# A change to a kernel

A Trainium2 kernel in Tile. Each change is traced through the code before it is run; then its result is given, and at the end why.

## The inputs

From the reference program:

~~~python
D_MODEL = 1024
BATCH = 1
SEQ = 512
DEPTH = 2
RW_HEADS = 8
RW_HEAD_DIM = 64
RW_WIDTH = RW_HEADS * RW_HEAD_DIM
RW_DECAY_RANK = 64
RW_ICLR_RANK = 64
RW_GATE_RANK = 128
RW_COLS = 3 * RW_WIDTH + RW_DECAY_RANK + RW_ICLR_RANK + RW_GATE_RANK
RW_GN_EPS = 64e-5
RET_HEADS = 4
RET_QK_DIM = 64
RET_V_DIM = 128
RET_QK_WIDTH = RET_HEADS * RET_QK_DIM
RET_V_WIDTH = RET_HEADS * RET_V_DIM
RET_COLS = 2 * RET_QK_WIDTH + 2 * RET_V_WIDTH
RET_CHUNK = 128
ROPE_BASE = 10000.0
SG_GROUPS = 4
SG_CHUNK = 128
SG_WIDTH = 512
SG_GROUP_DIM = SG_WIDTH // SG_GROUPS
SG_COLS = 2 * SG_WIDTH
N_BRANCH = 3
BRANCH_WIDTH = 512
GATE_COLS = N_BRANCH * D_MODEL
IN_COLS = RW_COLS + RET_COLS + SG_COLS + GATE_COLS
D_FF = 2816
CONV_WIDTH = 3
EPS = 1e-6
kernel_name = "hybrid_rwkv7_retention_sgu_gated_merge"
~~~

The reference program's inputs, by name, type and shape:

~~~text
x: float32 [1, 512, 1024]
norm1_g: float32 [2, 1024]
w_in: float32 [2, 1024, 7424]
rw_mu: float32 [2, 1792]
rw_w0: float32 [2, 512]
rw_w_up: float32 [2, 64, 512]
rw_a0: float32 [2, 512]
rw_a_up: float32 [2, 64, 512]
rw_g_up: float32 [2, 128, 512]
rw_k_k: float32 [2, 512]
rw_k_a: float32 [2, 512]
rw_r_k: float32 [2, 8, 64]
rw_lnx_g: float32 [2, 8, 64]
rw_lnx_b: float32 [2, 8, 64]
sg_ln_g: float32 [2, 512]
sg_ln_b: float32 [2, 512]
sg_w_s: float32 [2, 4, 128, 128]
sg_b: float32 [2, 4, 128]
w_branch: float32 [2, 3, 512, 1024]
w_out: float32 [2, 1024, 1024]
norm2_g: float32 [2, 1024]
ffn_w_up: float32 [2, 1024, 5632]
ffn_conv_w: float32 [2, 3, 5632]
ffn_conv_b: float32 [2, 5632]
ffn_w_down: float32 [2, 2816, 1024]
final_g: float32 [1024]
~~~

## The kernel

This version passes the check below. Parts that the changes do not touch are left out, as marked.

~~~python
import math
from contextlib import ExitStack, nullcontext, suppress
import numpy as np
import concourse.bass as bass
from concourse import mybir
F32 = mybir.dt.float32
F32R = mybir.dt.float32r
AF = mybir.ActivationFunctionType
ALU = mybir.AluOpType
AX = mybir.AxisListType
ADD, SUB, MUL, POW, MAX = ALU.add, ALU.subtract, ALU.mult, ALU.pow, ALU.max
L = 2
D = 1024
S = 512
NC = 4
NFF = 22
DFF = 2816
RWC, RETC, SGC = 1792, 1536, 1024
NU, NR, NFP = 31, 16, 39
FILL = (16, 2, 2)
NRAW = 3
AHEAD = {None: 2, "r": 3, "f": 3, "u": 5}
EXP_HALF = math.exp(-0.5)
PC = {}
_o = 0
for _n, _w in (("n1", 8), ("mu", 14), ("kk", 4), ("ka", 4), ("a0", 4), ("w0", 4), ("rk", 4), ("lg", 4), ("lb", 4),
               ("n2", 8), ("cw0", 44), ("cw1", 44), ("cw2", 44), ("cb", 44), ("fg", 8)):
    PC[_n] = _o
    _o += _w
NPC = _o
CC = {}
_o = 0
for _n, _w in (("ident", 128), ("le", 128), ("bones", 128), ("ones", 1), ("bones2", 2), ("rmask", 512), ("kdec", 4), ("rdec", 2), ("mhalf", 32)):
    CC[_n] = _o
    _o += _w
NCC = _o
class Emit:
    def __init__(self, ctx, tc, a, plan=None):
# ... lines 39 to 42 left out
        tp = lambda n, b, **k: ctx.enter_context(tc.tile_pool(name=n, bufs=b, **k))
        self.cp = tp("cp", 1)
        self.wp = tp("wp", 2)
        self.up = tp("up", NU)
        self.rg = tp("rg", NR)
        self.sp = tp("sp", 2)
        self.pa = tp("pa", 4, space=bass.MemoryType.PSUM)
        self.ps = tp("ps", 4, space=bass.MemoryType.PSUM)
        self.dp = tp("dp", 1, space=bass.MemoryType.DRAM)
        self.cnt = 0
    def nm(self, s):
        self.cnt += 1
        return f"{s}_{self.cnt}"
    def u(self, shape=(128, 512), dt=F32, n="u"):
        return self.up.tile(list(shape), dt, name=self.nm(n), tag="u")
    def acc(self, shape=(128, 512)):
        return self.pa.tile(list(shape), F32, name=self.nm("acc"), tag="acc")
    def sm(self, shape=(128, 512)):
        return self.ps.tile(list(shape), F32, name=self.nm("sm"), tag="sm")
    def small(self, shape, n="s", bufs=None):
        kw = {} if bufs is None else {"bufs": bufs}
        return self.sp.tile(list(shape), F32, name=self.nm(n), tag=n, **kw)
    def rw(self, shape, n, bufs):
        return self.rwp.tile(list(shape), F32, name=self.nm(n), tag=n, bufs=bufs)
    def r(self, shape=(128, 512), dt=F32, n="r"):
        return self.rg.tile(list(shape), dt, name=self.nm(n), tag="r")
    def unit(self, name, l, i, c0, n=512):
        at = len(self.used)
        self.used.append((name, l, i, c0, n, self.pool))
        if self.plan is None:
            self.load(self.used[at])
            self.part(self.used[at])
            return self.parts.pop()
        assert self.plan[at] == self.used[at]
        while self.npart < len(self.plan):
            u = self.plan[self.npart]
            if self.npart > at and (self.npart - at > AHEAD[u[5]] or u[5] == "f" and self.fp is None):
                break
            while self.nraw < min(self.npart + NRAW, len(self.plan)):
                self.load(self.plan[self.nraw])
            self.part(u)
        return self.parts.pop(0)
    def load(self, u):
        name, l, i, c0, n, _ = u
        raw = self.wp.tile([128, 512], F32, name=self.nm("wr"), tag="wr", bufs=NRAW)
        with self.tc.high_priority():
            self.nc.sync.dma_start(raw[:, :n], self.a[name][l, i][:, c0:c0 + n])
        self.raws.append(raw)
        self.nraw += 1
    def part(self, u):
        raw, n, pool = self.raws.pop(0), u[4], u[5]
        if pool is None:
            hi, lo = [self.wp.tile([128, 512], F32R, name=self.nm(t), tag=t, bufs=3) for t in ("wh", "wl")]
        else:
            hi, lo = [{"f": self.f, "r": self.r, "u": self.u}[pool](dt=F32R, n=t) for t in ("sh", "sl")]
        with self.tc.high_priority() if pool is None else nullcontext():
            self.nc.scalar.copy(hi[:, :n], raw[:, :n])
            self.nc.vector.tensor_tensor(lo[:, :n], raw[:, :n], hi[:, :n], op=SUB)
        self.parts.append((hi, lo))
        self.npart += 1
    def split(self, src, al=None):
        al = al or self.u
        hi, lo = al(dt=F32R, n="hi"), al(dt=F32R, n="lo")
        self.nc.scalar.copy(hi, src)
        self.nc.vector.tensor_tensor(lo, src, hi, op=SUB)
        return hi, lo
    def mm3(self, ps, w, x, start, stop):
        (wh, wl), (xh, xl) = w, x
        mm = self.nc.tensor.matmul
        mm(ps, wh, xl, start=start, stop=False)
        mm(ps, wh, xh, start=False, stop=False)
        mm(ps, wl, xh, start=False, stop=stop)
    def matF(self, ps, w, xs):
        for _ in self.matFg(ps, w, xs):
            pass
    def matFg(self, ps, w, xs):
        K = len(xs)
        for k0 in range(0, K, 4):
            nk = min(4, K - k0)
            hi, lo = self.unit(*w[:3], w[3] + k0 * 128, nk * 128)
            for j in range(nk):
                k = k0 + j
                sl = slice(j * 128, j * 128 + 128)
                self.mm3(ps, (hi[:, sl], lo[:, sl]), xs[k], k == 0, k == K - 1)
            yield
    def colF(self, l, idx):
        ps = self.acc()
        self.matF(ps, ("wall", l, idx, 0), self.h)
        return ps
    def supK(self, l, idx):
        pss = [self.acc() for _ in range(NC)]
        for k in range(8):
            w = self.unit("wall", l, idx + k // 2, k % 2 * 512)
            xh, xl = self.h[k]
            for c in range(NC):
                cs = slice(c * 128, c * 128 + 128)
                self.mm3(pss[c], (xh[:, cs], xl[:, cs]), w, k == 0, k == 7)
            yield
        return pss
    def supT(self, l, idx):
        w = [self.unit("wall", l, idx + k // 2, k % 2 * 512) for k in range(8)]
        for c in range(NC):
            ps = self.acc()
            for k in range(8):
                (wh, wl), (xh, xl) = w[k], self.h[k]
                xh, xl = xh[:, c * 128:c * 128 + 128], xl[:, c * 128:c * 128 + 128]
                self.mm3(ps, (xh, xl), (wh, wl), k == 0, k == 7)
            yield c, ps
    def norm_z(self, st, xj, gname):
        g = self.p(gname, len(st["z"]))
        hi, lo = self.u(dt=F32R, n="hi"), self.u(dt=F32R, n="lo")
        self.nc.scalar.activation(hi, xj, AF.Copy, scale=g)
        self.nc.vector.scalar_tensor_tensor(lo, xj, g, hi, op0=MUL, op1=SUB)
        st["z"].append((hi, lo))
    def norm_sq(self, st, xj):
        sq = self.u(n="sq")
        self.nc.scalar.activation(sq, xj, AF.Square)
        if st["acc"] is not None:
            self.nc.vector.tensor_tensor(sq, st["acc"], sq, op=ADD)
        st["acc"] = sq
    def norm_new(self):
        return {"z": [], "acc": None}
    def norm_stats(self, st):
        nc = self.nc
        pt = self.sm((128, 4))
        for c in range(NC):
            nc.tensor.matmul(pt[:, c:c + 1], st["acc"][:, c * 128:c * 128 + 128], self.c("ones")[:, 0:1], start=True, stop=True)
        ms = self.small((128, 4), "ms")
        nc.vector.tensor_scalar(ms, pt, 1.0 / D, 1e-6, op0=MUL, op1=ADD)
        self.rsT = self.small((128, 4), "rs")
        nc.gpsimd.tensor_tensor(self.rsT, ms, self.c("mhalf")[:, 0:4], op=POW)
    def norm_rows(self):
        pb = self.sm()
        for c in range(NC):
            self.nc.tensor.transpose(pb[:, c * 128:c * 128 + 128], self.rsT[:, c:c + 1].to_broadcast([128, 128]), self.c("ident"))
        self.rsF = self.small((128, 512), "rsF", bufs=1)
        self.nc.scalar.copy(self.rsF, pb)
    def firstF(self, l, ids, st):
        self.h = st["z"]
        pss = [self.acc() for _ in ids]
        gs = [self.matFg(ps, ("wall", l, i, 0), self.h) for ps, i in zip(pss, ids)]
        for n in range(2):
            for i, g in enumerate(gs):
                next(g)
                if n == 1 and i == 0:
                    self.norm_stats(st)
        self.norm_rows()
        return pss
    def c(self, n):
        i = list(CC).index(n)
        end = list(CC.values())[i + 1] if i + 1 < len(CC) else NCC
        return self.con[:, CC[n]:end]
    def p(self, n, j):
        return self.pc[:, PC[n] + j:PC[n] + j + 1]
    def run(self):
        nc, tc, a, V = self.nc, self.tc, self.a, self.nc.vector
        self.con = self.cp.tile([128, NCC], F32, name="con")
        self.rst = self.cp.tile([128, 512], F32, name="rst")
        self.bonesR = self.cp.tile([128, 128], F32R, name="bonesR")
        V.memset(self.rst, 1.0)
        wu = self.acc()
        for i in range(8):
            nc.tensor.matmul(wu[:, 0:256], self.rst[:, 0:128], self.rst[:, 256:512], start=True, stop=True)
        self.load_pc(0)
        st = self.norm_new()
        xs = [self.u(n="x") for _ in range(8)]
        with tc.high_priority():
            for j in range(8):
                (nc.sync if j == 0 else nc.gpsimd if j % 2 else nc.scalar).dma_start(xs[j], a["xT"][:, j, :])
        for j in range(8):
            self.norm_z(st, xs[j], "n1")
# ... lines 214 to 217 left out
        for l in range(L):
# ... lines 219 to 224 left out
            if l == L - 1:
                self.finish(l, act, x, st["acc"])
            self.rp.__exit__(None, None, None)
            self.fp = None
    def load_pc(self, l):
        self.pc = self.sp.tile([128, NPC], F32, name=self.nm("pc"), tag="pc")
        with self.tc.high_priority():
            self.nc.scalar.dma_start(self.pc, self.a["pcols"][l])
    def mixer(self, l, nst):
        self.pool = None
        with self.tc.tile_pool(name=f"rw{l}", bufs=1) as rp:
            self.rwp = rp
            self.filler = self.fillers(l)
            st = self.rwkv(l, nst)
        for _ in self.filler:
            pass
        self.rp = self.tc.tile_pool(name=f"ff{l}", bufs=NFP)
        self.fp = self.rp.__enter__()
        self.pool = "f"
        sg, out = self.sgu_v(l), self.rwkv_out(l, *st)
        for step in (sg, sg, out, sg, out, sg, out, out):
            next(step)
        yrw = self.yrw
        self.ret_heads()
        mg = []
        self.pool = "r"
        for c in range(NC):
            self.ret_chunk(c)
            self.merge(l, 0, yrw, mg, range(2 * c, 2 * c + 2))
        yret = self.ret_out()
        ysg = self.sgu_u(l)
        out = []
        for m in range(8):
            self.merge(l, 1, yret, mg, [m])
            out += self.merge(l, 2, ysg, mg, [m])
        return out
    def fillers(self, l):
        yield from self.gates(l)
        yield from self.ret_proj(l)
    def gates(self, l):
        self.gd = {}
        for br in range(3):
            for m in range(8):
                pg = self.acc()
                yield from self.matFg(pg, ("wall", l, 34 + br * 8 + m, 0), self.h)
                t = self.u(n="gth")
                self.nc.vector.tensor_tensor(t, pg, self.rsF, op=MUL)
                self.nc.scalar.activation(t, t, AF.Tanh, scale=0.5)
                d = self.dp.tile([128, 512], F32, name=self.nm("gd"))
                self.nc.scalar.dma_start(d, t)
                self.gd[br, m] = d
    def fill(self, n):
        for _ in range(n):
            next(self.filler, None)
    def f(self, shape=(128, 512), dt=F32, n="a"):
        return self.fp.tile(list(shape), dt, name=self.nm(n), tag="a")
    def rwkv(self, l, nst):
        nc, V, A, a = self.nc, self.nc.vector, self.nc.scalar, self.a
        T, P = nc.tensor, nc.gpsimd
        q8 = lambda t: t.rearrange("p (c t) -> p c t", t=64)
# ... lines 285 to 297 left out
        nc.scalar.dma_start(wua, a["wua"][l])
        Wh, Wl = self.split(wua)
        ready = dict(zip((12, 4, 0), self.firstF(l, (12, 4, 0), nst)))
        def col(m):
            ps = ready.pop(m) if m in ready else self.colF(l, m)
            p = self.r(n="rwp")
            V.tensor_tensor(p, ps, self.rsF, op=MUL)
            t = self.r(n="rwc")
            A.activation(t, p, AF.Identity, scale=omu[:, m:m + 1])
            V.scalar_tensor_tensor(t[:, 1:], p[:, :511], self.p("mu", m), t[:, 1:], op0=MUL, op1=ADD)
            return t
        wa = col(12)
        A.activation(wa[0:64, :], wa[0:64, :], AF.Tanh)
        Xh, Xl = self.split(wa)
        GB = self.rwp.tile([128, 32, 128], F32, name=self.nm("GB"))
        F = self.rwp.tile([128, 4, 8], F32, name=self.nm("F"))
        ub = self.rwp.tile([128, 4, 2, 64], F32, name=self.nm("UB"))
# ... lines 315 to 318 left out
        def cols3(m):
            kc.append(col(4 + m))
            rc.append(col(m))
            Vf.append(col(8 + m))
        def prep(m):
# ... lines 324 to 339 left out
            for i in range(4):
                T.matmul(pn[:, i, :], kkn[:, i * 128:i * 128 + 128], self.c("bones2"), start=True, stop=True)
            V.tensor_scalar(nw[:, m], pn, 1e-24, None, op0=MAX)
            A.activation(ld, pL, AF.Tanh, scale=0.5, bias=haw[:, 4 + m:5 + m])
            V.tensor_scalar(ld, ld, -0.5 * EXP_HALF, -0.5 * EXP_HALF, op0=MUL, op1=ADD)
            V.tensor_tensor_scan(ci, self.rst, ld, 0.0, op0=MUL, op1=ADD)
            V.tensor_tensor(cx[:, :, 1:65], q8(ci), q8(ci)[:, :, 31:32].to_broadcast([128, 8, 64]), op=SUB)
            V.tensor_scalar(cx[:, :, 0:1], q8(ci)[:, :, 31:32], -1.0, None, op0=MUL)
            Eout = ci
# ... lines 349 to 368 left out
            for g in range(2):
                pgs = [self.sm((128, 4, 128)) for _ in range(2)]
                for j in range(4):
                    c = 4 * g + j
                    for h in range(2):
                        T.matmul(pgs[h][:, j, :], bk[hv[h], c, :, :].rearrange("p a t -> p (a t)"), ag[hv[h], h, c, :], start=True, stop=True)
                for h in range(2):
                    o = 1 - h
# ... lines 377 to 381 left out
            d = bk[:, 0:7].rearrange("p c a t -> p c (a t)")
            P.tensor_tensor(d, d, f.unsqueeze(2).to_broadcast([128, 7, 128]), op=MUL)
            V.scalar_tensor_tensor(kp, r, self.p("rk", m), kp, op0=MUL, op1=MUL)
            kh, kl = self.split(kp, self.r)
            pbn = self.sm()
            T.matmul(pbn, self.bonesR, kl, start=True, stop=False)
            T.matmul(pbn, self.bonesR, kh, start=False, stop=True)
            V.tensor_tensor(kp, v, pbn, op=MUL)
            AG.append(ag); BK.append(bk); bv.append(kp)
# ... lines 391 to 403 left out
        V.tensor_scalar(gd, gd, 0.5, 0.5, op0=MUL, op1=ADD)
# ... lines 405 to 410 left out
        def vpair(c):
            pv = self.sm((128, 4, 128))
            for m in range(4):
                T.transpose(pv[:, m, :], Vf[m][:, c * 64:c * 64 + 128], self.c("ident"))
            wp = self.rw((128, 2, 4, 2, 64), "cs", 3)
            for i in range(2):
                W[c + i] = wp[:, i]
                for h in range(2):
                    A.copy(W[c + i][hv[1 - h], :, h, :], pv[hv[i], :, 64 * h:64 * h + 64])
# ... lines 420 to 422 left out
        for c in range(8):
# ... lines 424 to 438 left out
            for o, i in ((px, 0), (py, 64)):
                for m in range(4):
                    for h in range(2):
                        T.matmul(o[hv[h], m, :], AG[m][:, h, c, i:i + 64], w[:, m, h, :], start=m == 0, stop=i == 0, skip_group_check=True)
            A.copy(ub[hv[0], :, 0, :], px[hv[0]])
            V.tensor_copy(ub[hv[1], :, 1, :], px[hv[1]])
            self.fill(FILL[2])
            pu = self.sm((128, 2, 4, 64))
            for m in range(4):
                for h in range(2):
                    T.matmul(pu[hv[h], 0, m, :], GB[:, 8 * m + c, 0:64], ub[:, m, h, :], start=m == 0, stop=True, skip_group_check=True)
            A.copy(w[hv[0], :, 0, :], pu[hv[0], 0])
            V.tensor_copy(w[hv[1], :, 1, :], pu[hv[1], 0])
# ... lines 452 to 454 left out
            if c < 7:
                for m in range(4):
                    for h in range(2):
                        T.matmul(pu[hv[h], 1, m, :], bt[:, m, hv[h]], w[:, m, h, :], start=False, stop=True, skip_group_check=True)
                wn = W[c + 1]
                for h in range(2):
                    d = wn[hv[h], :, h, :]
                    if c == 0:
                        V.tensor_copy(d, pu[hv[h], 1])
                    else:
                        V.tensor_tensor(d, pu[hv[h], 1], fS[hv[h]], op=ADD)
                if c < 6:
                    fS = self.rw((128, 4, 64), "fS", 2)
                    for h in range(2):
                        P.tensor_tensor(fS[hv[h]], wn[hv[h], :, h, :], F[hv[h], :, c + 1:c + 2].to_broadcast([64, 4, 64]), op=MUL)
            for m in range(4):
                for h in range(2):
                    T.matmul(py[hv[h], m, :], GB[:, 8 * m + c, 64:128], ub[:, m, h, :], start=False, stop=True, skip_group_check=True)
            yr = hv[c % 2]
            for h in range(2):
# ... lines 475 to 479 left out
            V.tensor_reduce(s1, h8(y), axis=AX.X, op=ADD)
            V.tensor_scalar(s1, s1, 1.0 / 64, None, op0=MUL)
            V.tensor_tensor(h8(y), h8(y), s1.unsqueeze(2).to_broadcast([128, 8, 64]), op=SUB)
            sq = self.r(n="ysq")
            A.activation(sq, y, AF.Square)
            s2 = self.small((128, 8), "s2")
            V.tensor_reduce(s2, h8(sq), axis=AX.X, op=ADD)
            V.tensor_scalar(s2, s2, 1.0 / 64, 64e-5, op0=MUL, op1=ADD)
            rs = self.small((128, 8), "rs8")
            nc.gpsimd.tensor_tensor(rs, s2, self.c("mhalf")[:, 0:8], op=POW)
            V.tensor_tensor(h8(y), h8(y), rs.unsqueeze(2).to_broadcast([128, 8, 64]), op=MUL)
            yT.append(y)
        return yT, bv, gd
    def rwkv_out(self, l, yT, bv, gd):
        nc, V, A, T, a = self.nc, self.nc.vector, self.nc.scalar, self.nc.tensor, self.a
        gup = self.f()
        nc.scalar.dma_start(gup, a["gup"][l])
        gw, gx = self.split(gup, self.f), self.split(gd, self.f)
        self.yrw = []
        for m in range(4):
            ms = slice(m * 128, m * 128 + 128)
            pt = self.sm()
            for c in range(NC):
                T.transpose(pt[:, c * 128:c * 128 + 128], yT[c][:, ms], self.c("ident"))
            t = self.f(n="yF")
            A.activation(t, pt, AF.Identity, scale=self.p("lg", m), bias=self.p("lb", m))
            V.tensor_tensor(t, t, bv[m], op=ADD)
            pg = self.sm()
            self.mm3(pg, (gw[0][:, ms], gw[1][:, ms]), gx, True, True)
            V.tensor_tensor(t, t, pg, op=MUL)
            self.yrw.append(self.split(t, self.f))
            yield
    def solve(self, G, n2):
        V, A, T = self.nc.vector, self.nc.scalar, self.nc.tensor
        flat = lambda t: t.rearrange("p t s -> p (t s)")
        grp = [slice(32 * i, 32 * i + 32) for i in range(4)]
        def diag(d):
            for i, R in enumerate(grp):
                g = G[R, :, 32 * (i % 2):32 * (i % 2) + 32]
                o, s = (d[R], g) if d is GD else (g, d[R])
                if i < 2:
                    A.copy(o, s)
                else:
                    self.nc.gpsimd.tensor_copy(o, s)
        GD = self.rw((128, 32, 32), "cs", 3)
        diag(GD)
        NS = self.rw((128, 32, 32), "cs", 3)
        TS = self.rw((128, 32, 32), "cs", 3)
        TMP = self.rwp.tile([128, 288], F32, name=self.nm("TMP"))
        V.memset(TS, 0.0)
        V.memset(flat(TS)[:, 0:1024:33], 1.0)
        V.transpose(NS, GD.rearrange("p u t -> p t u"))
        nu = TMP[:, 256:288]
        V.transpose(nu, n2)
        V.tensor_tensor(NS, NS, nu.unsqueeze(1).to_broadcast([128, 32, 32]), op=MUL)
        for k in range(31):
            r, c = 31 - k, k + 1
            tmp = TMP[:, :r * c].rearrange("p (r c) -> p r c", c=c)
            V.tensor_tensor(tmp, NS[:, k + 1:, k:k + 1].to_broadcast([128, r, c]),
                            TS[:, k:k + 1, :c].to_broadcast([128, r, c]), op=MUL)
            V.tensor_tensor(TS[:, k + 1:, :c], TS[:, k + 1:, :c], tmp, op=ADD)
        V.tensor_tensor(TS, TS, nu.unsqueeze(2).to_broadcast([128, 32, 32]), op=MUL)
        TD = self.rw((128, 32, 32), "cs", 3)
        V.transpose(TD.rearrange("p u s -> p s u"), TS.rearrange("p t s -> p s t"))
        TT = self.rw((128, 32, 32), "cs", 3)
        V.transpose(TT.rearrange("p u t -> p t u"), TS)
        diag(TT)
        lo = [slice(64 * h, 64 * h + 32) for h in range(2)]
        hi = [slice(64 * h + 32, 64 * h + 64) for h in range(2)]
        self.fill(FILL[0])
        for g in range(2):
            self.fill(FILL[1])
            us = range(16 * g, 16 * g + 16)
            zs = self.r((128, 16, 32), n="zs")
            z = [self.sm((128, 16, 32)) for _ in range(2)]
            for i, u in enumerate(us):
                for h in range(2):
                    T.matmul(z[h][hi[h], i, :], G[lo[h], u, 32:64], TD[lo[h], u, :], start=True, stop=True)
            for h in range(2):
                A.copy(zs[hi[h]], z[h][hi[h]])
            pt = [self.sm((128, 16, 32)) for _ in range(2)]
            for i, u in enumerate(us):
                for h in range(2):
                    T.matmul(pt[h][lo[h], i, :], zs[hi[h], i, :], TT[hi[h], u, :], start=True, stop=True)
            for h in range(2):
                A.copy(G[lo[h], 16 * g:16 * g + 16, 32:64], pt[h][lo[h]])
    def ret_proj(self, l):
        nc, V, A, a = self.nc, self.nc.vector, self.nc.scalar, self.a
        pss = yield from self.supK(l, 14)
        self.ro, self.kd, self.vt, self.yg, self.R = [], [], [], [], None
        for c, ps in enumerate(pss):
            if c % 2 == 0:
                tab = [self.u((128, 2, 256), n="tab") for _ in range(2)]
                for i in range(2):
                    nc.scalar.dma_start(tab[i], a["rot"][:, i, c:c + 2, :])
                kd2 = self.u((128, 2, 256), n="kd")
            s = self.u(n="qs")
            A.activation(s, ps, AF.Identity, scale=self.rsT[:, c:c + 1])
            src = s.rearrange("p (h e d) -> p h e d", e=2, d=32)
            Cc, Ss = [t[:, c % 2, :].rearrange("p (h d) -> p h d", d=32) for t in tab]
            o = self.u(n="ro")
            ov = o.rearrange("p (h e d) -> p h e d", e=2, d=32)
            b = self.u((128, 8, 2, 32), n="rb_")
            V.tensor_tensor(ov, src, Cc.unsqueeze(2).to_broadcast([128, 8, 2, 32]), op=MUL)
            V.tensor_tensor(b[:, :, 0, :], src[:, :, 1, :], Ss, op=MUL)
            V.tensor_tensor(b[:, :, 1, :], src[:, :, 0, :], Ss, op=MUL)
            V.tensor_tensor(ov[:, :, 0, :], ov[:, :, 0, :], b[:, :, 0, :], op=SUB)
            V.tensor_tensor(ov[:, :, 1, :], ov[:, :, 1, :], b[:, :, 1, :], op=ADD)
            self.ro.append(o)
            V.tensor_tensor(kd2[:, c % 2, :].rearrange("p (h d) -> p h d", d=64), o[:, 256:512].rearrange("p (h d) -> p h d", d=64),
                            self.c("kdec").unsqueeze(2).to_broadcast([128, 4, 64]), op=MUL)
            self.kd.append(kd2[:, c % 2, :])
        pss = yield from self.supK(l, 18)
        for c, ps in enumerate(pss):
            t = self.u(n="vt")
            A.activation(t, ps, AF.Identity, scale=self.rsT[:, c:c + 1])
            self.vt.append(t)
        pss = yield from self.supK(l, 22)
        for c, ps in enumerate(pss):
            g, th = self.u(n="sgg"), self.u(n="sth")
            A.activation(g, ps, AF.Identity, scale=self.rsT[:, c:c + 1])
            A.activation(th, g, AF.Tanh, scale=0.5)
            V.scalar_tensor_tensor(g, th, 1.0, g, op0=ADD, op1=MUL)
            self.yg.append(g)
    def ret_heads(self):
        A, V, T = self.nc.scalar, self.nc.vector, self.nc.tensor
        self.qB, self.kF = [], []
        for j in range(2):
            row = [self.r((128, 2, 2, 128), n="qB") for _ in range(2)]
            for q in row:
                for h in range(2):
                    self.nc.gpsimd.memset(q[64 * h:64 * h + 64, :, 1 - h, :], 0.0)
            self.qB.append(row)
        for j in range(4):
            pt = self.sm((128, 4, 128))
            for c in range(NC):
                T.transpose(pt[:, c, :], self.ro[c][:, j * 128:j * 128 + 128], self.c("ident"))
            if j < 2:
                for i in range(2):
                    for h in range(2):
                        hs = slice(64 * h, 64 * h + 64)
                        (A.copy if h else V.tensor_copy)(self.qB[j][i][hs, :, h, :], pt[hs, 2 * i:2 * i + 2, :])
            else:
                t = self.r((128, 4, 128), n="kF")
                A.copy(t, pt)
                self.kF.append(t)
    def ret_chunk(self, c):
        nc, V, A, T = self.nc, self.nc.vector, self.nc.scalar, self.nc.tensor
        R, v, g = self.R, self.vt[c], self.yg[c]
        q = [self.qB[j][c // 2][:, c % 2] for j in range(2)]
        scs = []
        for j in range(2):
            pS = self.sm((128, 2, 128))
            T.matmul(pS, self.kF[j][:, c, :], q[j], start=True, stop=True)
            sc = self.u((128, 2, 128), n="sc")
            V.tensor_tensor(sc, pS, self.c("rmask")[:, 256 * j:256 * j + 256].rearrange("p (h i) -> p h i", i=128), op=MUL)
            scs.append(sc)
        for j in range(2):
            pO = self.sm((128, 2, 128))
            if c > 0:
                for h in range(2):
                    T.matmul(pO[:, h, :], q[j][:, h, :], R[:, j, :], start=h == 0, stop=False, skip_group_check=True)
            for h in range(2):
                hs = slice((2 * j + h) * 128, (2 * j + h) * 128 + 128)
                T.matmul(pO[:, h, :], scs[j][:, h, :], v[:, hs], start=c == h == 0, stop=True, skip_group_check=True)
            y = self.u((128, 2, 128), n="ry")
            A.copy(y, pO)
            sq = self.u((128, 2, 128), n="rsq")
            A.activation(sq, y, AF.Square)
            ss = self.small((128, 2), "rss")
            V.tensor_reduce(ss, sq, axis=AX.X, op=ADD)
            V.tensor_scalar(ss, ss, 4.0 / 128, 4e-6, op0=MUL, op1=ADD)
            rr = self.small((128, 2), "rrr")
            nc.gpsimd.tensor_tensor(rr, ss, self.c("mhalf")[:, 0:2], op=POW)
            for h in range(2):
                o = g[:, (2 * j + h) * 128:(2 * j + h) * 128 + 128]
                V.scalar_tensor_tensor(o, y[:, h, :], rr[:, h:h + 1], o, op0=MUL, op1=MUL)
        if c < NC - 1:
            pk = self.sm((128, 2, 128))
            for h in range(4):
                hs = slice(64 * (h % 2), 64 * (h % 2) + 64)
                T.matmul(pk[hs, h // 2, :], self.kd[c][:, h * 64:h * 64 + 64], v[:, h * 128:h * 128 + 128], start=True, stop=True)
            Rn = self.small((128, 2, 128), "R")
            if c == 0:
                V.tensor_copy(Rn, pk)
            else:
                for j in range(2):
                    V.scalar_tensor_tensor(Rn[:, j, :], R[:, j, :], self.c("rdec")[:, j:j + 1], pk[:, j, :], op0=MUL, op1=ADD)
            self.R = Rn
    def ret_out(self):
        out = []
        for h in range(4):
            pt = self.sm()
            for c in range(NC):
                self.nc.tensor.transpose(pt[:, c * 128:c * 128 + 128], self.yg[c][:, h * 128:h * 128 + 128], self.c("ident"))
            out.append(self.split(pt, self.f))
        return out
    def sgu_v(self, l):
        nc, V, A, a = self.nc, self.nc.vector, self.nc.scalar, self.a
        lg, lb = self.u(), self.u()
        nc.scalar.dma_start(lg, a["sglg"][l:l + 1, :].to_broadcast([128, 512]))
        nc.scalar.dma_start(lb, a["sglb"][l:l + 1, :].to_broadcast([128, 512]))
        self.vg = []
        for c, ps in self.supT(l, 30):
            v = self.r(n="sgv")
            A.activation(v, ps, AF.Gelu, scale=self.rsT[:, c:c + 1])
            st = self.small((128, 6), "bst")
            V.bn_stats(st, v)
            mv = self.small((128, 2), "bmv")
            V.bn_aggr(mv, st)
            ve = self.small((128, 1), "bve")
            V.tensor_scalar(ve, mv[:, 1:2], 1e-6, None, op0=ADD)
            rs = self.small((128, 1), "brs")
            nc.gpsimd.tensor_tensor(rs, ve, self.c("mhalf")[:, 0:1], op=POW)
            V.tensor_scalar(v, v, mv[:, 0:1], rs[:, 0:1], op0=SUB, op1=MUL)
            V.tensor_tensor(v, v, lg, op=MUL)
            V.tensor_tensor(v, v, lb, op=ADD)
            self.vg.append(v)
            yield
    def sgu_u(self, l):
        nc, V, A, T, a = self.nc, self.nc.vector, self.nc.scalar, self.nc.tensor, self.a
        bs = self.u((128, 4, 128))
        nc.scalar.dma_start(bs.rearrange("p g i -> p (g i)"), a["sgb"][l:l + 1, :].to_broadcast([128, 512]))
        ws = self.u((128, 4, 128))
        nc.scalar.dma_start(ws, a["sgw"][l])
        V.tensor_tensor(ws, ws, self.c("le").unsqueeze(1).to_broadcast([128, 4, 128]), op=MUL)
        out = []
        for g in range(4):
            pu = self.colF(l, 26 + g)
            ug = self.u(n="sgu")
            V.tensor_tensor(ug, pu, self.rsF, op=MUL)
            A.activation(ug, ug, AF.Gelu)
            pm = self.sm((128, 4, 128))
            for c in range(NC):
                T.matmul(pm[:, c, :], self.vg[c][:, g * 128:g * 128 + 128], ws[:, g, :], start=True, stop=True)
            t = self.u((128, 4, 128), n="sgm")
            V.tensor_tensor(t, pm, bs[:, g, :].unsqueeze(1).to_broadcast([128, 4, 128]), op=ADD)
            t2 = t.rearrange("p c i -> p (c i)")
            V.tensor_tensor(t2, t2, ug, op=MUL)
            out.append(self.split(t2, self.f))
        return out
    def merge(self, l, br, y, mg, ms):
        nc, V = self.nc, self.nc.vector
        out = []
        for m in ms:
            t = self.f(n="gth")
            nc.gpsimd.dma_start(t, self.gd[br, m])
            ps = self.acc()
            self.matF(ps, ("wall", l, 58 + br * 4 + m // 2, m % 2 * 512), y)
            V.scalar_tensor_tensor(t, t, 1.0, ps, op0=ADD, op1=MUL)
            if br == 0:
                mg.append(t)
                continue
            V.tensor_tensor(mg[m], mg[m], t, op=ADD)
            if br == 2:
                out.append(self.split(mg[m], self.f))
        return out
    def wout(self, l, mg, xd, st):
        nc, V = self.nc, self.nc.vector
        out = []
        for m in range(8):
            xi = self.u(n="xi")
            nc.sync.dma_start(xi, xd[m])
            ps = self.acc()
            self.matF(ps, ("wall", l, 70 + m, 0), mg)
            V.scalar_tensor_tensor(xi, ps, 0.5, xi, op0=MUL, op1=ADD)
            out.append(xi)
# ... lines 747 to 749 left out
    def ffn_up(self, l, st):
        nc, V, A = self.nc, self.nc.vector, self.nc.scalar
        nt = [0]
        def at():
            nt[0] += 1
            return (self.f if nt[0] <= NFP else self.r)(dt=F32R, n="ah")
        act = []
        first = self.firstF(l, (78, 79), st)
        for i in range(NFF):
            cs = []
            for j in (i, NFF + i):
                ps = first.pop(0) if first else self.colF(l, 78 + 2 * i + (j >= NFF))
                u = self.u(n="fu")
                V.tensor_tensor(u, ps, self.rsF, op=MUL)
# ... lines 764 to 778 left out
    def ffn_down(self, l, act, x, st):
        nc, V = self.nc, self.nc.vector
        if l < L - 1:
            self.load_pc(l + 1)
        xd = []
        for m in range(8):
            if l == L - 1 and m == 7:
                break
            ps = self.acc()
            self.matF(ps, ("wdn", l, m, 0), act)
            V.scalar_tensor_tensor(x[m], ps, 0.5, x[m], op0=MUL, op1=ADD)
# ... lines 790 to 792 left out
            if l < L - 1:
                d = self.dp.tile([128, 512], F32, name=self.nm("xd"))
                nc.gpsimd.dma_start(d, x[m])
                xd.append(d)
        return x, xd
    def finish(self, l, act, x, acc):
        nc, V, A, T = self.nc, self.nc.vector, self.nc.scalar, self.nc.tensor
        self.pool = "u"
        w = [self.unit("wdn", l, 7, k * 512, min(512, DFF - k * 512)) for k in range(6)]
        pt = self.sm((128, 4))
        for c in range(NC):
            T.matmul(pt[:, c:c + 1], acc[:, 128 * c:128 * c + 128], self.c("ones"), start=c == 0, stop=False, skip_group_check=True)
        hs = [slice(0, 256), slice(256, 512)]
        pss = [self.acc((128, 256)) for _ in range(2)]
        def prod(h, k0, k1):
            for k in range(k0, k1):
                ks = slice(k % 4 * 128, k % 4 * 128 + 128)
                (wh, wl), (xh, xl) = w[k // 4], act[k]
                self.mm3(pss[h], (wh[:, ks], wl[:, ks]), (xh[:, hs[h]], xl[:, hs[h]]), k == 0, k == NFF - 1)
        def stats(h):
            xi = x[7][:, hs[h]]
            V.scalar_tensor_tensor(xi, pss[h], 0.5, xi, op0=MUL, op1=ADD)
            sq = self.u((128, 256), n="sq")
            A.activation(sq, xi, AF.Square)
            for e in range(2):
                c = 2 * h + e
                T.matmul(pt[:, c:c + 1], sq[:, 128 * e:128 * e + 128], self.c("ones"), start=False, stop=True, skip_group_check=True)
            ms, rs = self.small((128, 2), "ms"), self.small((128, 2), "rs")
            V.tensor_scalar(ms, pt[:, 2 * h:2 * h + 2], 1.0 / D, 1e-6, op0=MUL, op1=ADD)
            nc.gpsimd.tensor_tensor(rs, ms, self.c("mhalf")[:, 0:2], op=POW)
            return rs
        def out(h, rs):
            pb = self.sm((128, 256))
            for e in range(2):
                T.transpose(pb[:, 128 * e:128 * e + 128], rs[:, e:e + 1].to_broadcast([128, 128]), self.c("ident"))
            for j in range(8):
                t = self.u((128, 256), n="o")
                V.scalar_tensor_tensor(t, x[j][:, hs[h]], self.p("fg", j), pb, op0=MUL, op1=MUL)
                (nc.sync if j % 2 else nc.scalar).dma_start(self.a["out"][:, j, hs[h]], t)
        prod(0, 0, NFF)
        prod(1, 0, 3)
# ... lines 834 to 840 left out
_INV_FREQ = [float.fromhex(s) for s in (
# ... lines 842 to 847 left out
    "0x1.a38fca0000000p-11 0x1.37b8240000000p-11 0x1.cf31380000000p-12 0x1.5822940000000p-12 "
    "0x1.ff5c2c0000000p-13 0x1.7bec160000000p-13 0x1.1a44b60000000p-13 0x1.a36e2e0000000p-14").split()]
def _constants():
    i = np.arange(128)
# ... lines 852 to 857 left out
    con["bones2"] = ((i[:, None] // 64) == np.arange(2)[None]).astype(np.float64)
    lg = np.log(1.0 - 2.0 ** (-5.0 - np.arange(4))).astype(np.float32).astype(np.float64)
    rm = le[:, None, :] * np.exp(-(i[:, None, None] + 1.0) * lg[None, :, None]) * 0.125
    con["rmask"] = rm.reshape(128, 512)
    con["kdec"] = np.exp((127.0 - i[:, None]) * lg[None]) * 0.125
    con["rdec"] = np.exp(128.0 * lg)[2 * np.arange(2)[None] + i[:, None] // 64]
    con["mhalf"] = np.full((128, 32), -0.5)
    c = np.concatenate([con[n] for n in CC], 1).astype(np.float32)
    ang = np.arange(S, dtype=np.float32)[:, None] * np.asarray(_INV_FREQ, np.float32)[None]
    cs = np.stack([np.cos(ang.astype(np.float64)), np.sin(ang.astype(np.float64))], 0)
    qd = np.exp((np.arange(S) % 128 + 1.0)[:, None] * lg[None])
    q = cs[:, :, None, :] * qd[None, :, :, None]
    k = np.repeat(cs[:, :, None, :], 4, 2)
    rot = np.stack([q, k], 2).reshape(2, 4, 128, 256).transpose(2, 0, 1, 3)
    return c, np.ascontiguousarray(rot).astype(np.float32)
def _chunks(w):
    K, N = w.shape
    return w.reshape(K // 128, 128, N // 128, 128).transpose(2, 1, 0, 3).reshape(N // 128, 128, K)
def _tblock(w):
    return w.reshape(4, 2, 128, 512).transpose(0, 2, 1, 3).reshape(4, 128, 1024)
def _cols(v):
    return v.reshape(-1, 128).T
def _layout(i):
    wall, wdn, pcols = [], [], []
    for l in range(L):
        w = i["w_in"][l]
# ... lines 884 to 894 left out
        parts.append(_chunks(i["ffn_w_up"][l]).reshape(2, NFF, 128, 1024).transpose(1, 0, 2, 3).reshape(2 * NFF, 128, 1024))
        wall.append(np.concatenate(parts, 0))
        wdn.append(_chunks(i["ffn_w_down"][l]))
        c = {"n1": i["norm1_g"][l], "mu": i["rw_mu"][l], "kk": i["rw_k_k"][l], "ka": i["rw_k_a"][l], "a0": i["rw_a0"][l], "w0": i["rw_w0"][l],
             "rk": i["rw_r_k"][l], "lg": i["rw_lnx_g"][l], "lb": i["rw_lnx_b"][l], "n2": i["norm2_g"][l],
             "cw0": i["ffn_conv_w"][l, 0], "cw1": i["ffn_conv_w"][l, 1], "cw2": i["ffn_conv_w"][l, 2],
             "cb": i["ffn_conv_b"][l], "fg": i["final_g"]}
        pcols.append(np.concatenate([_cols(c[n]) for n in PC], 1))
    con, rot = _constants()
    return {
        "xT": i["x"][0].T.reshape(8, 128, S).transpose(1, 0, 2),
        "con": con, "rot": rot,
        "wall": np.stack(wall), "wdn": np.stack(wdn), "pcols": np.stack(pcols),
        "wua": np.concatenate([i["rw_w_up"], i["rw_a_up"]], 1), "gup": i["rw_g_up"],
        "sglg": i["sg_ln_g"], "sglb": i["sg_ln_b"],
        "sgb": i["sg_b"].reshape(L, 512),
        "sgw": i["sg_w_s"].transpose(0, 3, 1, 2),
# ... lines 912 to 914 left out
def kernel(**inputs):
# ... lines 916 to 920 left out
    for last in (False, True):
        nc = _bacc.Bacc("TRN2", target_bir_lowering=False, num_devices=1)
        args = {n: nc.dram_tensor(n, v.shape, F32, kind="ExternalInput").ap() for n, v in arrays.items()}
        args["out"] = nc.dram_tensor("out", (128, 8, S), F32, kind="ExternalOutput").ap()
# ... lines 925 to 934 left out
~~~

## The check

Each version is built for the chip and then run in the instruction-level simulator with its race detector on. The run must end, and the outputs must be finite and agree with the reference within bounds. A version can fail by a data race, a semaphore race, a deadlock, NaN or inf, wrong values, a read of memory that it has not written, or a refusal by the build. The simulator fills memory that was never written with NaN and refuses most reads of bytes that still belong to an earlier tile. Tile gives a tile its slot at its first write; tiles of one tag take their slots in the order in which the code first writes them, while other ready work may be reordered; a deadlock over slots is found when the kernel is built. The race detector takes semaphore waits and drains, with what follows from them, as order. Queue order serves between TensorE's matmuls and transposes, except in the row-tile case below; on another engine it does not order a compute instruction's write after an earlier compute instruction's read, whatever the distance. It also counts as data races, when nothing orders them, two engines on one PSUM bank and 32-partition quadrant, reads included; two matmuls from different row tiles of one tiling mode into one bank and quadrant; and two Pool instructions in which different Q7 cores both read or both write the same 16 partitions, the cores being counted from each operand's start partition. A wait on an engine's compute instruction covers its earlier compute instructions. Most reads of SBUF or PSUM bytes last written under another tensor's name are refused, padding included.

## Change 1, to the kernel above

~~~diff
--- before.py
+++ after.py
@@ -139,15 +139,6 @@
                 self.mm3(pss[c], (xh[:, cs], xl[:, cs]), w, k == 0, k == 7)
             yield
         return pss
-    def supT(self, l, idx):
-        w = [self.unit("wall", l, idx + k // 2, k % 2 * 512) for k in range(8)]
-        for c in range(NC):
-            ps = self.acc()
-            for k in range(8):
-                (wh, wl), (xh, xl) = w[k], self.h[k]
-                xh, xl = xh[:, c * 128:c * 128 + 128], xl[:, c * 128:c * 128 + 128]
-                self.mm3(ps, (xh, xl), (wh, wl), k == 0, k == 7)
-            yield c, ps
     def norm_z(self, st, xj, gname):
         g = self.p(gname, len(st["z"]))
         hi, lo = self.u(dt=F32R, n="hi"), self.u(dt=F32R, n="lo")
@@ -241,17 +232,15 @@
         self.rp = self.tc.tile_pool(name=f"ff{l}", bufs=NFP)
         self.fp = self.rp.__enter__()
         self.pool = "f"
-        sg, out = self.sgu_v(l), self.rwkv_out(l, *st)
-        for step in (sg, sg, out, sg, out, sg, out, out):
-            next(step)
-        yrw = self.yrw
         self.ret_heads()
+        yrw = self.rwkv_out(l, *st)
         mg = []
         self.pool = "r"
         for c in range(NC):
             self.ret_chunk(c)
             self.merge(l, 0, yrw, mg, range(2 * c, 2 * c + 2))
         yret = self.ret_out()
+        self.sgu_affine(l)
         ysg = self.sgu_u(l)
         out = []
         for m in range(8):
@@ -261,6 +250,7 @@
     def fillers(self, l):
         yield from self.gates(l)
         yield from self.ret_proj(l)
+        yield from self.sgu_v(l)
     def gates(self, l):
         self.gd = {}
         for br in range(3):
@@ -495,7 +485,7 @@
         gup = self.f()
         nc.scalar.dma_start(gup, a["gup"][l])
         gw, gx = self.split(gup, self.f), self.split(gd, self.f)
-        self.yrw = []
+        out = []
         for m in range(4):
             ms = slice(m * 128, m * 128 + 128)
             pt = self.sm()
@@ -507,8 +497,8 @@
             pg = self.sm()
             self.mm3(pg, (gw[0][:, ms], gw[1][:, ms]), gx, True, True)
             V.tensor_tensor(t, t, pg, op=MUL)
-            self.yrw.append(self.split(t, self.f))
-            yield
+            out.append(self.split(t, self.f))
+        return out
     def solve(self, G, n2):
         V, A, T = self.nc.vector, self.nc.scalar, self.nc.tensor
         flat = lambda t: t.rearrange("p t s -> p (t s)")
@@ -566,13 +556,12 @@
     def ret_proj(self, l):
         nc, V, A, a = self.nc, self.nc.vector, self.nc.scalar, self.a
         pss = yield from self.supK(l, 14)
-        self.ro, self.kd, self.vt, self.yg, self.R = [], [], [], [], None
+        self.ro, self.vt, self.yg, self.R = [], [], [], None
         for c, ps in enumerate(pss):
             if c % 2 == 0:
                 tab = [self.u((128, 2, 256), n="tab") for _ in range(2)]
                 for i in range(2):
                     nc.scalar.dma_start(tab[i], a["rot"][:, i, c:c + 2, :])
-                kd2 = self.u((128, 2, 256), n="kd")
             s = self.u(n="qs")
             A.activation(s, ps, AF.Identity, scale=self.rsT[:, c:c + 1])
             src = s.rearrange("p (h e d) -> p h e d", e=2, d=32)
@@ -586,9 +575,6 @@
             V.tensor_tensor(ov[:, :, 0, :], ov[:, :, 0, :], b[:, :, 0, :], op=SUB)
             V.tensor_tensor(ov[:, :, 1, :], ov[:, :, 1, :], b[:, :, 1, :], op=ADD)
             self.ro.append(o)
-            V.tensor_tensor(kd2[:, c % 2, :].rearrange("p (h d) -> p h d", d=64), o[:, 256:512].rearrange("p (h d) -> p h d", d=64),
-                            self.c("kdec").unsqueeze(2).to_broadcast([128, 4, 64]), op=MUL)
-            self.kd.append(kd2[:, c % 2, :])
         pss = yield from self.supK(l, 18)
         for c, ps in enumerate(pss):
             t = self.u(n="vt")
@@ -655,10 +641,13 @@
                 o = g[:, (2 * j + h) * 128:(2 * j + h) * 128 + 128]
                 V.scalar_tensor_tensor(o, y[:, h, :], rr[:, h:h + 1], o, op0=MUL, op1=MUL)
         if c < NC - 1:
+            kd = self.r((128, 4, 64), n="kd")
+            V.tensor_tensor(kd, self.ro[c][:, 256:512].rearrange("p (h d) -> p h d", d=64),
+                            self.c("kdec").unsqueeze(2).to_broadcast([128, 4, 64]), op=MUL)
             pk = self.sm((128, 2, 128))
             for h in range(4):
                 hs = slice(64 * (h % 2), 64 * (h % 2) + 64)
-                T.matmul(pk[hs, h // 2, :], self.kd[c][:, h * 64:h * 64 + 64], v[:, h * 128:h * 128 + 128], start=True, stop=True)
+                T.matmul(pk[hs, h // 2, :], kd[:, h, :], v[:, h * 128:h * 128 + 128], start=True, stop=True)
             Rn = self.small((128, 2, 128), "R")
             if c == 0:
                 V.tensor_copy(Rn, pk)
@@ -676,12 +665,10 @@
         return out
     def sgu_v(self, l):
         nc, V, A, a = self.nc, self.nc.vector, self.nc.scalar, self.a
-        lg, lb = self.u(), self.u()
-        nc.scalar.dma_start(lg, a["sglg"][l:l + 1, :].to_broadcast([128, 512]))
-        nc.scalar.dma_start(lb, a["sglb"][l:l + 1, :].to_broadcast([128, 512]))
         self.vg = []
-        for c, ps in self.supT(l, 30):
-            v = self.r(n="sgv")
+        pss = yield from self.supK(l, 30)
+        for c, ps in enumerate(pss):
+            v = (self.r if c < 2 else self.u)(n="sgv")
             A.activation(v, ps, AF.Gelu, scale=self.rsT[:, c:c + 1])
             st = self.small((128, 6), "bst")
             V.bn_stats(st, v)
@@ -692,10 +679,15 @@
             rs = self.small((128, 1), "brs")
             nc.gpsimd.tensor_tensor(rs, ve, self.c("mhalf")[:, 0:1], op=POW)
             V.tensor_scalar(v, v, mv[:, 0:1], rs[:, 0:1], op0=SUB, op1=MUL)
+            self.vg.append(v)
+    def sgu_affine(self, l):
+        V, a = self.nc.vector, self.a
+        lg, lb = self.f(), self.f()
+        self.nc.scalar.dma_start(lg, a["sglg"][l:l + 1, :].to_broadcast([128, 512]))
+        self.nc.scalar.dma_start(lb, a["sglb"][l:l + 1, :].to_broadcast([128, 512]))
+        for v in self.vg:
             V.tensor_tensor(v, v, lg, op=MUL)
             V.tensor_tensor(v, v, lb, op=ADD)
-            self.vg.append(v)
-            yield
     def sgu_u(self, l):
         nc, V, A, T, a = self.nc, self.nc.vector, self.nc.scalar, self.nc.tensor, self.a
         bs = self.u((128, 4, 128))
~~~

### Trace

**Step 1. Hunks.**
- `supT` is removed. It used one `acc` bank per chunk and 8 units.
- `mixer`: the `sgu_v`/`rwkv_out` interleave goes. The order is now `ret_heads`, `rwkv_out`, the chunk loop, `ret_out`, `sgu_affine`, `sgu_u`.
- `fillers` gains `sgu_v`, so its 8 units are recorded with `self.pool` None instead of "f".
- `rwkv_out` becomes a plain function that returns a list.
- `ret_proj` drops `kd2` (tag u, 2 tiles).
- `ret_chunk` makes `kd` in tag r, shape (128, 4, 64), and reads `self.ro[c]`.
- `sgu_v` uses `supK` (4 `acc` banks). `v` is in tag r for c<2, else tag u.
- `sgu_affine` holds `lg`, `lb` in tag a of the ff pool.

**Step 2. `supK(l, 30)` against `supT`.** Both read `("wall", l, 30 + k//2, k%2*512)` and compute the same three products per k. `supK` holds 4 `acc` banks, and `pa` has 4. `ret_proj` calls it three times the same way, each time evacuating the banks. The gelu evacuates these four before the next `acc` use. Values are unchanged.

**Step 3. `kd`.** `kd[:, h, :]` is [128, 64] from `ro[c][:, 256:512]` times `kdec`, the same numbers as before. `V.tensor_tensor` writes the tile in full before the matmul reads it. All operands are in SBUF. Chunk 3 makes none and reads none. `ro[c]` is written in `ret_proj` and never overwritten under its name.

**Step 4. `sgu_affine`.** The scale and shift apply after normalisation, and `vg` is read only in `sgu_u`, which follows. The arithmetic matches. The two DMA writes of `lg`, `lb` precede their reads, and the waits are Tile's.

**Step 5. Tag u, 31 slots.** At the end of `ret_proj`: h 16, `ro` 4, `vt` 4, `yg` 4 = 28, plus a transient `th`. Then `sgv` 2 and 3 bring it to 30. Does `ret_chunk` fit? After `ret_heads`, `ro[3]` has had its last read, which leaves 29 held and 2 free: `sc` 0 and `sc` 1. The first `ry` needs a slot, and `sc` 0 is released by the j=0 matmuls. `rsq` needs another, and `sc` 1 is released by the j=1 matmuls into the next `sm` tile. Those depend on no `rsq`, so ready work may go ahead. It is tight, but no cycle shows here.

**Step 6. Which weights are prefetched into tag r?** `unit` breaks only on `self.npart - at > AHEAD[u[5]] or u[5] == "f" and self.fp is None`. Formerly "f" units followed the filler's None units, and the `fp is None` test stopped there. Now no unit is recorded with pool "f" between the filler and the merges, because `ret_heads` and `rwkv_out` call no `unit`. The plan goes from None units straight to "r" units.

Let T be the last `sgu_v` unit. At `at` = T-2, unit T+1 has distance 3, not above `AHEAD["r"]` = 3, so it is parted. At T-1, T+2 is. At T, T+3 is. Three units give six F32R tiles in tag r, written in code order before the first `sgv`, since the `supK` loop finishes before the gelu loop.

**Step 7. What else holds tag r then?** The results of `rwkv` are `yT, bv, gd`. `yT` has 4 tiles (`yT[c]`, c in `range(NC)`), `bv` has 4 (`bv[m]`), and `gd` is 1. The assignments of y and kp are in left-out lines. They outlive pool `rw{l}`, which closes before `rwkv_out`, so they are not there. Tag u cannot hold them either: the earlier version had 30 of 31 slots taken by h, `ro`, `kd`, `vt`, `yg` at that time. Their 512-wide neighbours (`ysq`, the split of `kp`, `col`'s results) are `self.r`. So tag r holds 9, and 9 + 6 = 15 of `NR` = 16.

**Step 8. Does this count agree with the passing code?** There the six prefetched "r" tiles also preceded `sgv` 0, since `supT` called all its units first. 15 + `sgv` 0 = 16. `sgv` 1 took the slot of `gd`, released by its split into tag a. `sgv` 2 took `bv[0]` after the first `out` step, and `sgv` 3 took `bv[1]`. The last two steps released `bv[2]`, `bv[3]` and the four `yT` tiles, six slots for the four `qB` and two `kF`. `rwkv_out`'s `sm` tiles came before those of `ret_heads`. The interleave fits the count exactly.

**Step 9. New order of tag r.** Six weight tiles, `sgv` 0, `sgv` 1, `qB` ×4, `kF` ×2. `sgv` 0 takes slot 16. `sgv` 1 can take `gd`'s, because the split of `gd` needs only tag a slots and the scheduler may bring it forward. Now held: `yT` 4 + `bv` 4 + weights 6 + `sgv` 2 = 16. The first `qB` memset finds no free slot. What can release one?
- A weight tile: only after merge matmuls, which read `yrw`, made by `rwkv_out`.
- `sgv` 0, 1: only after `sgu_u`.
- `bv[0]`: after `V.tensor_tensor(t, t, bv[m], op=ADD)`, which needs `rwkv_out`'s first `pt = self.sm()`.
- `yT`: after transposes into those same `pt` tiles.

**Step 10. Can `rwkv_out` get an `sm` bank?** Pool `ps` has 4 slots. `ret_heads`, now earlier in code, first writes four `sm` tiles, j = 0..3. `rwkv_out`'s first `pt` is the fifth. Tile 0 or 1 is released only by copies into `qB[j][i]`, tile 2 or 3 only by `A.copy(t, pt)` into `kF`. All six destinations are tag r and queue behind the blocked `qB[0][0]`. Same-tag first writes keep code order, so the fifth `sm` tile cannot pass the four.

The cycle is closed: `qB` waits for a tag r slot, that slot waits for `rwkv_out`, `rwkv_out` waits for an `sm` bank, and that bank waits for `qB`. If the filler ended inside `rwkv` instead, more r tiles would be live, not fewer.

**Step 11. Pass without a plan.** With `self.plan is None` nothing is prefetched: 9 + 2 + 6 = 17, and `gd`'s release makes it 16. That pass can get through; the planned one cannot.

**Step 12. Remaining place: `kd` in tag r.** Once the merges run, `qB`, `kF`, `sgv` hold 8, prefetch holds 6, and `kd` makes 15. This would fit.

**Step 13. Weighing.** Values, initialisation and engine rules hold in the printed lines. The one fault is the slot cycle across tags r and sm, on every schedule that keeps tag order. It rests on y and kp being in tag r, which step 8 supports. The forecast is a deadlock found while the kernel is built.

Verdict before the run: it deadlocks (chance of passing: 6 in 100).

### Result

The version deadlocked.

~~~text
DeadlockException: Deadlock detected!
Tile wr_772_3875 (needed by I-3876, InstDMACopy from kernel.py::89) is waiting for a slot of tag 'wr' of pool 'wp' (bufs=3); all of that tag's slots are held by wr_687_3600, wr_690_3618, wr_767_3853.
Tile qB_713_3683 (needed by I-3685, InstMemset from kernel.py::597) is waiting for a slot of tag 'r' of pool 'rg' (bufs=16); all of that tag's slots are held by rwc_107_436, rwc_149_645, rwc_191_854, rwc_87_347, sgv_693_3636, sgv_698_3647, sh_685_3584, sh_688_3602, sh_691_3620, sl_686_3585, sl_689_3603, sl_692_3621, y_355_1812, y_427_2212, y_499_2612, y_565_2997.
Tile sm_728_3737 (needed by I-3738, InstMatmult from kernel.py::493) is waiting for a slot of tag 'sm' of pool 'ps' (bufs=4); all of that tag's slots are held by sm_717_3695, sm_718_3704, sm_719_3713, sm_721_3720.
If the tiles on a line above must be live at the same time, raise bufs= for their tag or give some of them another tag.
  line 917, in kernel: with suppress(_Noted), _tile.TileContext(nc, schedule_with_timeline_sim=True) as tc, ExitStack() as ctx:
~~~

## Trying a fix

Steps 9 and 10 found this fault: `qB_713` waits on tag `r`, full with four `rwc`, four `y`, two `sgv`, three `sh` and three `sl`; `sm_728` waits on four `sm` tiles. Running `rwkv_out` before `ret_heads` supplies the releases without raising `NR`.

~~~diff
--- before.py
+++ after.py
@@ -233,6 +233,6 @@
         self.fp = self.rp.__enter__()
         self.pool = "f"
+        yrw = self.rwkv_out(l, *st)
         self.ret_heads()
-        yrw = self.rwkv_out(l, *st)
         mg = []
         self.pool = "r"
~~~

`rwkv_out` writes no tag `r` tile, so its banks recycle and it frees eight slots. `qB` and `kF` take six: 14 held, 15 with `kd`, of 16. Later weight tiles reuse slots freed by merge matmuls. Tag `u` is the risk: 29 held at the first chunk, then `sc` twice, with `ry` and `rsq` waiting for those two. The matmuls that release them need neither, so a second cycle looks unlikely. Chance of passing: 86 in 100.

The patched version passed the check.

The pass confirms that with `rwkv_out` first the build completes and the outputs agree; it was not run on a chip. The patch cures the fault for the check. It gives up the change's order of these two calls, and `ret_heads` now waits behind `rwkv_out` for tags `sm` and `r`. The "eight slots" rest on left-out lines. Raising `NR` by six, if SBUF has room, is another place, untested.

## Why change 1 failed

The deciding rule, given with the check and borne out by the message, is that a slot is taken at first write and tiles of one tag are first written in code order. The kernel before the change was protected by the interleaved `for step in (sg, sg, out, sg, out, sg, out, out)`, which finished `rwkv_out` before `ret_heads`. The `wr` line is likely downstream: held raw tiles whose splits need later `r` slots.

On a chip. The build stops while the instructions are being ordered, so no program exists and nothing reaches a chip.

The trace in hindsight. The forecast was right, and steps 9 and 10 decided it.

Step 7 rested on left-out assignments of y and `kp`. The holders named `y` settle that y is in tag `r`, those named `rwc` fit the `kp` tiles of `bv`, and the absence of `gd` fits its early release. Step 6's three prefetched pairs are confirmed by the `sh` and `sl` holders.

Two remarks remain guesses. Step 10's "more r tiles would be live, not fewer" was not run, and step 11's "That pass can get through" is not shown by the message. The `wr` line was not foreseen. Step 12 found that `kd` would fit. The patched version builds with `kd`, `qB` and `kF` all in tag `r`, which agrees with its count of 15 but does not measure it.

To carry over. When a change reorders stages that share small rotating pools, count the holders of each tag at the new first write, including tiles prefetched for later stages. Then check that whatever frees them does not need a slot of another tag, in SBUF or PSUM, queued behind tiles that are released only by writes into the full tag.
